# A change to a kernel

A Trainium2 kernel in Tile. Each change is traced through the code before it is run; then its result is given, and at the end why.

## The inputs

From the reference program:

~~~python
D_MODEL = 1024
BATCH = 1
SEQ = 512
DEPTH = 2
GRID_W = 64
CTX_LEN = 256
D_FF = 4 * D_MODEL
D_MIX = D_MODEL
CHUNK = 64
Q_BLOCK = 128
EPS = 1e-6
ROPE_THETA = 10000.0
GLA_H = 8
GLA_DK = D_MIX // (4 * GLA_H)
GLA_DV = D_MIX // (2 * GLA_H)
GLA_LR = 16
GLA_TAU = 16.0
ATT_H = 8
ATT_KV = 2
ATT_HD = D_MIX // (2 * ATT_H)
ML_H = 8
ML_HD = D_MIX // (2 * ML_H)
ML_D = ML_H * ML_HD
CONV_W = 3
RET_H = 8
RET_HD = D_MIX // (2 * RET_H)
RET_D = RET_H * RET_HD
AB_SIZES = (GLA_H * GLA_DK, GLA_H * GLA_DK, GLA_H * GLA_DV, GLA_H * GLA_DV, GLA_LR, GLA_LR, ATT_H * ATT_HD, ATT_KV * ATT_HD, ATT_KV * ATT_HD)
AB_IN = sum(AB_SIZES)
CD_SIZES = (ML_D, ML_D, RET_D, RET_D, RET_D, RET_D)
CD_IN = sum(CD_SIZES)
N_EVEN = (DEPTH + 1) // 2
N_ODD = DEPTH // 2
kernel_name = 'hybrid_gla_gqa_mlstm_retention_dit'
_drawn_inputs = setup_inputs
def setup_inputs(seed: int = 0) -> dict:
    key = jax.random.key(seed)
    ks = iter(jax.random.split(key, 32))
    def nrm(shape, s):
        return jax.random.normal(next(ks), shape, jnp.float32) * s
    f_bias = jnp.linspace(3.0, 6.0, ML_H, dtype=jnp.float32)
    ret_logit = jnp.log(2.0 ** (5.0 + jnp.arange(RET_H, dtype=jnp.float32)) - 1.0)
    return {
        'x': nrm((BATCH, SEQ, D_MODEL), 1.0),
        'c': nrm((BATCH, D_MODEL), 1.0),
        'ctx': nrm((BATCH, CTX_LEN, D_MODEL), 1.0),
        'c_ctx': nrm((D_MODEL,), 1.0),
        'ada_w': nrm((DEPTH, D_MODEL, 6 * D_MODEL), D_MODEL ** -0.5),
        'ada_b': nrm((DEPTH, 6 * D_MODEL), 0.02),
        'norm_g': 1.0 + nrm((DEPTH, 4, D_MODEL), 0.05),
        'w_out': nrm((DEPTH, D_MIX, D_MODEL), D_MIX ** -0.5),
        'mlp_w1': nrm((DEPTH, D_MODEL, D_FF), D_MODEL ** -0.5),
        'mlp_w2': nrm((DEPTH, D_FF, D_MODEL), D_FF ** -0.5),
        'ab_w_in': nrm((N_EVEN, D_MODEL, AB_IN), D_MODEL ** -0.5),
        'gla_w_gate': nrm((N_EVEN, 2, GLA_LR, GLA_H * GLA_DK), GLA_LR ** -0.5),
        'gla_b_gate': nrm((N_EVEN, 2, GLA_H * GLA_DK), 0.02),
        'gla_norm_g': 1.0 + nrm((N_EVEN, GLA_DV), 0.05),
        'att_qk_norm_g': 1.0 + nrm((N_EVEN, 2, ATT_HD), 0.05),
        'cd_w_in': nrm((N_ODD, D_MODEL, CD_IN), D_MODEL ** -0.5),
        'ml_conv_w': nrm((N_ODD, CONV_W, ML_D), CONV_W ** -0.5),
        'ml_conv_b': nrm((N_ODD, ML_D), 0.02),
        'ml_w_qkv': nrm((N_ODD, 3, ML_H, ML_HD, ML_HD), ML_HD ** -0.5),
        'ml_w_gate': nrm((N_ODD, 2, 3 * ML_D, 2 * ML_H), (3 * ML_D) ** -0.5),
        'ml_b_gate': jnp.concatenate([nrm((N_ODD, 2, ML_H), 0.1), f_bias + nrm((N_ODD, 2, ML_H), 0.1)], axis=-1),
        'ml_norm_g': 1.0 + nrm((N_ODD, ML_HD), 0.05),
        'ml_skip': 1.0 + nrm((N_ODD, ML_D), 0.05),
        'ret_decay_logit': ret_logit + nrm((N_ODD, 2, RET_H), 0.1),
        'ret_norm_g': 1.0 + nrm((N_ODD, RET_HD), 0.05),
    }
def setup_inputs(seed=0):
    import zlib
    import numpy as np
    out = dict(_drawn_inputs(seed))
    spreads = {}
    factors = {'gla_b_gate': 7.603,
     'att_qk_norm_g': 8.0,
     'ml_conv_b': 3.916,
     'ml_norm_g': 30.167,
     'ml_skip': 31.104,
     'ret_norm_g': 23.725,
     'gla_norm_g': 3.093}
    for name, (base, spread) in spreads.items():
        noise = np.random.default_rng([zlib.crc32(name.encode()), seed]).standard_normal(out[name].shape)
        drawn = base * np.exp(spread * noise) if base else spread * noise
        out[name] = jnp.asarray(drawn.astype(out[name].dtype))
    for name, factor in factors.items():
        out[name] = (out[name] * factor).astype(out[name].dtype)
    return out
~~~

## The kernel

This version passes the check below. Parts that the changes do not touch are left out, as marked.

~~~python
from contextlib import ExitStack, contextmanager
import numpy as np
import concourse.bass as bass
import concourse.tile as tile
from concourse import mybir
F32 = mybir.dt.float32
F32R = mybir.dt.float32r
I32 = mybir.dt.int32
AF = mybir.ActivationFunctionType
ALU = mybir.AluOpType
AX = mybir.AxisListType
PSUM = bass.MemoryType.PSUM
DRAM = bass.MemoryType.DRAM
D = 1024
NT = 6
TOK = 768
# ... lines 17 to 19 left out
def _consts():
    f = np.float32
    p = np.arange(128)
    same = (p[:, None] // 64) == (p[None, :] // 64)
    cols = {}
# ... lines 25 to 30 left out
        cols[k] = cols[k] / 16.0
    indf = np.zeros((128, 6, 11))
    indb = np.zeros((128, 6, 11))
    for c in range(12):
        t, cc = divmod(c, 2)
        sf, sb = gla_slot(c)
        if sf is not None:
            indf[64 * cc:64 * cc + 64, t, sf] = 1 / 16.0
        if sb is not None:
            indb[64 * cc:64 * cc + 64, t, sb] = 1 / 16.0
    cols["indf"] = indf.reshape(128, 66)
    cols["indb"] = indb.reshape(128, 66)
    j = p[:, None] % 64
    i = np.arange(64)[None, :]
# ... lines 45 to 55 stand in the diff
    cols["wgm"] = np.concatenate([(q == 0) | (q == 2) | (p[:, None] == 96), (q == 1) | (p[:, None] == 97)], 1) * 1.0
    n = np.arange(512)
    inv = 10000.0 ** (-np.arange(0, 32, 2, dtype=f) / f(32))
    ar = (n // 64)[:, None].astype(f) * inv.astype(f)
    ac = (n % 64)[:, None].astype(f) * inv.astype(f)
    cos = np.concatenate([np.cos(ar), np.cos(ar), np.cos(ac), np.cos(ac)], 1)
    sin = np.concatenate([-np.sin(ar), np.sin(ar), -np.sin(ac), np.sin(ac)], 1)
    cols["cos"] = cos.reshape(4, 128, 64).transpose(1, 0, 2).reshape(128, 256)
    cols["sin"] = sin.reshape(4, 128, 64).transpose(1, 0, 2).reshape(128, 256)
    k = np.arange(128)
    cols["df"] = np.maximum(k[None, :] - p[:, None], 0)
# ... lines 67 to 81 left out
def gla_slot(c):
    sf = c if c <= 10 else None
    if c < 4:
        sb = 7 + c
    else:
        sb = c - 5 if c >= 5 else None
    return sf, sb
def tile_slot(t):
    sf = t if t <= 4 else None
    if t < 2:
        sb = 3 + t
    else:
# ... lines 94 to 100 stand in the diff
_L1R_CONST = ["df", "db", "md", "rexp"]
_CORDER = _P_CONST + _L0_CONST + _ROPE + ["rsel"] + _L1M_CONST + _L1S_CONST + _L1R_CONST
def const_array():
    c = _consts()
    return np.ascontiguousarray(np.concatenate([c[k] for k in _CORDER], 1))
# ... lines 106 to 111 left out
    return off, o
PLAN = {
    "start": "tttttt",
    "gla": "GGGqGlGaaGlGqaaGGaGllaaaGqaaaGaGlGlaGqGaaa",
    "att": "QQSSSSQSSSfSVSfSSSVSfSSSVfQSSSVSSVSSSVfQfVSSVSfVSVQSSVSVSVfVSVSSVSVSSVSVSVMSVSMVSVSVSSVSVSVMVVVVVVVM",
# ... lines 117 to 122 stand in the diff
        self.tc, self.nc, self.a, self.out = tc, tc.nc, a, out
        self.n = 0
        self.coff, self.cn = const_offsets()
    def T(self, pool, shape, dt=F32, tag=None, bufs=None):
        self.n += 1
        kw = {}
        if bufs:
            kw["bufs"] = bufs
        nm = f"x{self.n}"
        return pool.tile(shape, dt, name=nm, tag=tag or nm, **kw)
    @contextmanager
    def pool(self, name, side=None, space=None, bufs=1):
# ... lines 135 to 147 left out
    def pa(self):
        return self.T(self.ps, [128, 1024], F32, tag="A", bufs=2)
    def pb(self):
        return self.T(self.ps, [128, 512], F32, tag="B", bufs=2)
    def pm(self):
        return self.T(self.ps, [128, 512], F32, tag="M", bufs=1)
    def po(self):
        return self.T(self.ps, [128, 512], F32, tag="O", bufs=1)
# ... lines 156 to 158 left out
    def big(self, pool, dt=F32, n=TOK):
        return self.T(pool, [128, 4 * n], dt, tag="big", bufs=4).rearrange("p (k n) -> p k n", k=4)
    def split(self, hi, lo, src):
        self.nc.scalar.copy(hi, src)
        self.nc.vector.tensor_tensor(out=lo, in0=src, in1=hi.bitcast(F32), op=ALU.subtract)
    def rstd(self, ss, w, n):
        nc = self.nc
        st = lambda: self.T(self.cst, [128, 16], F32, tag="st", bufs=16)[:, :w]
# ... lines 167 to 188 left out
    def ada_setup(self):
        nc = self.nc
        cc = self.T(self.cst, [16, 128])
# ... lines 192 to 199 left out
        ps = self.pb()
        nc.tensor.transpose(ps[:, :16], t, self.C["ident"][:16, :16])
        nc.vector.tensor_copy(self.sT[:, :, 0:2], ps[:, :16].rearrange("p (j k) -> p k j", j=2))
        self.mod = {}
    def ada_steps(self, layer, parts, ps):
        nc = self.nc
        W = self.a["ada_w"][layer]
        c0, nw = parts[0] * 1024, len(parts)
        n = 256 * nw
        for k in range(8):
            rs = []
            for h in range(nw):
                raw = self.T(self.w1, [128, 1024], F32, tag="raw", bufs=3)
# ... lines 213 to 220 left out
    def ada_finish(self, layer, parts, ps, n, rows):
        nc = self.nc
        raw = self.T(self.w1, [128, 1024], F32, tag="raw", bufs=3)
        bt, gm = raw[:, :n], raw[:, n:2 * n]
        nc.gpsimd.memset(bt, 0.0)
        nc.gpsimd.memset(gm, 1.0)
        cut = lambda ap: ap.rearrange("(g n) -> g n", n=n)
        off = 0.0
        for i, part in enumerate(parts):
            gain = {1: 0, 2: 1, 4: 2, 5: 3}.get(part)
            for r in rows[i]:
                nc.sync.dma_start(out=bt[r, :], in_=cut(self.a["ada_b"][layer, part * 1024:(part + 1) * 1024]))
                if gain is not None:
                    nc.sync.dma_start(out=gm[r, :], in_=cut(self.a["norm_g"][layer, gain]))
            off = 1.0 if part in (1, 4) else 0.0
        assert len(parts) == 1 or not any(p in (1, 4) for p in parts)
        nc.vector.tensor_tensor(out=bt, in0=bt, in1=ps, op=ALU.add)
# ... lines 238 to 253 stand in the diff
                                  in_=W[kk * 256:(kk + 1) * 256, c0 + x * 512:c0 + (x + 1) * 512].rearrange("(k p) n -> p k n", p=128))
# ... lines 255 to 270 stand in the diff
        j = 0 if stream == "lat" else 1
        self.nc.sync.dma_start(out=t, in_=md[j:j + 1, o:o + 1024].to_broadcast([128, 1024]))
        return t
    def startup(self, uT):
        nc = self.nc
        W = self.a["ada_w"][0]
        with self.pool("p0") as pp:
            rows = self.T(pp, [24, 128])
            nc.sync.dma_start(out=rows[0:16, :], in_=self.a["ada_b"][0, 0:2048].rearrange("(r p) -> r p", p=128))
            nc.sync.dma_start(out=rows[16:24, :], in_=self.a["norm_g"][0, 0].rearrange("(r p) -> r p", p=128))
            pt = self.pb()
# ... lines 282 to 285 left out
            w, md = {}, {}
            def tokens(t):
                xt = self.T(pp, [128, 1024], F32, tag="xt", bufs=5)
                nc.sync.dma_start(out=xt, in_=self.x_in(t))
                ss = self.T(self.cst, [128, 1], F32, tag="ss", bufs=8)
# ... lines 291 to 299 left out
            def shifts(d):
                raw = self.T(pp, [128, 8, 2, 128], F32, tag="ad", bufs=3)
# ... lines 302 to 311 left out
                pc = self.pb()
# ... lines 313 to 318 left out
            def modulate(d):
# ... lines 320 to 323 left out
                hi, lo = uT[0][d // 4][:, d % 4], uT[1][d // 4][:, d % 4]
# ... lines 325 to 336 left out
            acc = [a0[:, :512], a0[:, 512:], a1[:, :512], a1[:, 512:], self.pm(), self.po()]
# ... lines 338 to 343 left out
    def prep(self, xt, gs, sh, un, uT, col):
        nc = self.nc
        ss = self.T(self.cst, [128, 1], F32, tag="ss", bufs=8)
# ... lines 347 to 356 left out
    def post(self, y, xt, gg, jk):
        nc = self.nc
        ss = self.T(self.cst, [128, 1], F32, tag="ss", bufs=8)
# ... lines 360 to 363 left out
    def post_halves(self, ss, xt, yg, out=None):
# ... lines 365 to 373 left out
    def w_split(self, pool, n, dmas, tags=("wh", "wl"), into=None):
        raw = self.T(self.w1, [128, 1024], F32, tag="raw", bufs=3)
        dmas(raw)
        hi, lo = into or [self.T(pool, [128, 1024], F32R, tag=t) for t in tags]
        self.split(hi[:, :n], lo[:, :n], raw[:, :n])
        return hi, lo
    def w_unit(self, W, segs, kk, into=None):
        n = sum(w for _, w in segs)
        def dm(raw):
            o = 0
            for c0, w in segs:
                dst = raw[:, :2 * n].rearrange("p (k n) -> p k n", k=2)[:, :, o:o + w]
                self.nc.sync.dma_start(out=dst, in_=W[kk * 256:(kk + 1) * 256, c0:c0 + w].rearrange("(k p) n -> p k n", p=128))
                o += w
        hi, lo = self.w_split(self.w1, 2 * n, dm, into=into)
# ... lines 389 to 399 stand in the diff
    def proj_steps(self, W, segs, uT, tiles, evac, both=False, w=None):
        n = sum(w for _, w in segs)
        w = w or self.w_cols(W, segs)
        for t in tiles:
            ps = (self.pmo if both else self.pm)()
            for k in range(8):
                st = [uT[i][k // 4][:, k % 4, t * 128:(t + 1) * 128] for i in range(2)]
                self.mm3(ps[:, :n], st, w[k], k == 0, k == 7)
            evac(t, ps)
            yield
    def proj_ch(self, *args, **kw):
        for _ in self.proj_ch_steps(*args, **kw):
            pass
    def proj_ch_steps(self, W, c0, uT, lo_tok, evac, both=True):
        w = self.w_cols(W, [(c0, 512)])
        spans = [(0, 512), (512, 768)] if lo_tok == 0 else [(256, 768)]
        for fs in ((0, 1), (2, 3)):
            ps = {}
            for s0, s1 in spans:
                for f in fs:
                    if f not in ps:
                        ps[f] = self.pa() if lo_tok == 0 else self.pmo() if both else self.pm()
                    for k in range(8):
                        st = [w[k][i][:, f * 128:(f + 1) * 128] for i in range(2)]
                        mv = [uT[i][k // 4][:, k % 4, s0:s1] for i in range(2)]
# ... lines 425 to 432 left out
    def w_out_unit(self, layer, k, xw=None, into=None):
# ... lines 434 to 443 left out
    def out_proj(self, layer, ws, yT, src, dst, uT, rest, xw, tiles, tc0, shared=0):
        nc = self.nc
        W = self.a["w_out"][layer]
# ... lines 447 to 450 left out
        def proj(t):
            ps = self.pa()
            c = t * 128 - tc0
            for n in range(2):
                for k in range(8):
                    st = [yT(i, k)[:, c:c + 128] for i in range(2)]
                    mv = [ws[k][i][:, n * 512:(n + 1) * 512] for i in range(2)]
# ... lines 458 to 460 left out
        for t in tiles:
            stream = "ctx" if t < 2 else "lat"
            if stream != cur:
# ... lines 464 to 466 left out
                sh = self.bcast(rest, layer, 3, stream, *tag("sh", 1))
# ... lines 468 to 472 left out
            self.post(pss.pop(t), xt, gg, un)
            nc.sync.dma_start(out=dst(t), in_=xt)
            self.prep(xt, gs, sh, un, uT, t * 128 - tc0)
    def mlp(self, layer, uT, n, hp, hpool, yacc, xw, spans, done, side=iter(())):
# ... lines 477 to 483 stand in the diff
            return self.w_split(self.w1, 1024, lambda raw: nc.sync.dma_start(out=raw, in_=W2[f * 128:(f + 1) * 128, :]))
        def matmuls(w1, ps, s0, s1):
            for k in range(8):
                st = [w1[i][:, k * 128:(k + 1) * 128] for i in range(2)]
                mv = [uT[i][k // 4][:, k % 4, s0:s1] for i in range(2)]
                for p, c0, c1 in ps:
                    if c0 <= s0 and s1 <= c1:
                        self.mm3(p[:, s0 - c0:s1 - c0], st, mv, k == 0, k == 7)
        def wide():
            return [(self.pa(), 0, n)]
# ... lines 494 to 500 stand in the diff
                    nc.scalar.activation(out=hT[0][:, f, c0:c1], in_=h[:, c0:c1], func=AF.Square)
            if f < 3:
                nc.scalar.activation(out=hT[0][:, f], in_=h, func=AF.Square)
            for p, c0, c1 in ps:
                nc.vector.tensor_tensor(out=h[:, c0:c1], in0=h[:, c0:c1], in1=p[:, :c1 - c0], op=ALU.mult)
                if f == 3:
# ... lines 507 to 539 stand in the diff
                        st = [hT[i][:, f, t * 128:(t + 1) * 128] for i in range(2)]
                        mv = [w2[f][i][:, m * 512:(m + 1) * 512] for i in range(2)]
                        self.mm3(ps, st, mv, f == 0, f == 3)
# ... lines 543 to 558 stand in the diff
        ss = self.T(self.cst, [128, 16], F32, tag="st", bufs=16)[:, :w]
        nc.vector.tensor_reduce(out=ss, in_=scr, axis=AX.X, op=ALU.add)
        r = self.rstd(ss, w, nd)
        nc.vector.tensor_tensor(out=out, in0=o, in1=r.unsqueeze(2).to_broadcast([128, w, nd]), op=ALU.mult)
        return r
    def gla(self, ga, gqk, gv, lr, done):
        nc, C = self.nc, self.C0
        mm = nc.tensor.matmul
# ... lines 567 to 580 stand in the diff
        nc.vector.tensor_scalar(out=lo, in0=lo, scalar1=C["wgm"][:, 1:2], scalar2=None, op0=ALU.mult)
        nc.vector.scalar_tensor_tensor(out=wgr, in0=wgr.bitcast(F32), scalar=C["wgm"][:, 0:1], in1=lo, op0=ALU.mult, op1=ALU.add)
        st = self.T(ga, [128, 6, 128], F32, tag="E", bufs=1)
        nc.gpsimd.memset(st[:, :, 96:128], 0.0)
        nc.gpsimd.memset(st[:, :, 96:98], 1.0)
        for g in range(2):
            nc.scalar.copy(st[:, :, 32 * g:32 * g + 32].bitcast(F32R), lr)
        nc.vector.tensor_tensor(out=st[:, :, 64:96], in0=lr, in1=st[:, :, 0:32], op=ALU.subtract)
        pt = self.pa()
        for t in range(6):
# ... lines 591 to 600 stand in the diff
                mm(pz[:, t * 128:(t + 1) * 128], lrT[:, t * 128:(t + 1) * 128], wgr[:, p * 128:(p + 1) * 128], start=True, stop=True)
            t1 = self.T(ga, [128, 768], F32, tag="t1", bufs=2)
            lg = self.T(ga, [128, 768], F32, tag="lg", bufs=1)
            nc.scalar.activation(out=t1, in_=pz[:, :768], func=AF.Abs)
# ... lines 605 to 619 stand in the diff
            pc = cum("trif", "trib")
# ... lines 621 to 644 stand in the diff
            nc.vector.tensor_tensor(out=dec, in0=dec, in1=C["greset"], op=ALU.mult)
            D0 = self.T(ga, [128, 768], F32, tag="t1", bufs=2)
            nc.scalar.copy(D0[:, :704].rearrange("p (e s) -> p e s", s=11), dec.unsqueeze(1).to_broadcast([128, 64, 11]))
            pu = self.pa()
# ... lines 649 to 687 stand in the diff
            for h in range(2):
                nc.vector.copy_predicated(As[:, h * 384:(h + 1) * 384].rearrange("p (t i) -> p t i", i=64),
                                          C["upper"].bitcast(I32).unsqueeze(1).to_broadcast([128, 6, 64]),
                                          pA[1][:, h].rearrange("p (t i) -> p t i", i=64))
            Av = As.rearrange("p (x i) -> p x i", i=64)
            nc.vector.tensor_tensor(out=Av, in0=Av, in1=C["diag2"].unsqueeze(1).to_broadcast([128, 12, 64]), op=ALU.mult)
            po = self.pa()
            for kind in range(2):
                for x in range(12):
                    t, h = divmod(x, 2)
                    for cc in range(2):
                        c = 2 * t + cc
                        R = slice(64 * cc, 64 * cc + 64)
                        o = po[R, x * 64:(x + 1) * 64]
# ... lines 702 to 709 stand in the diff
            self.norm_heads(ov, 12, t1.rearrange("p (x i) -> p x i", i=64), gqk[p].rearrange("p (x i) -> p x i", i=64))
            done(p)
            yield
    def rope(self, eng, x, w, cos, sin, t1, nt):
        xs = lambda ap: ap.rearrange("p t h (a b c) -> p t h a b c", a=2, b=2)
        x6, t6 = xs(x), xs(t1)
        s5 = sin.rearrange("p t (a b c) -> p t a b c", a=2, b=2)
        for t in range(nt):
# ... lines 718 to 789 left out
    def attention(self, at, qs_d, kst, av, yA, fill, gating):
        nc = self.nc
        mm = nc.tensor.matmul
# ... lines 793 to 801 left out
        st = lambda: self.T(self.cst, [128, 16], F32, tag="st", bufs=16)[:, :8]
        P, rs, qs, held = [[] for _ in range(6)], [st() for _ in range(6)], [], []
# ... lines 804 to 881 left out
    def layer0(self):
        nc, a = self.nc, self.a
        uT = self.new_uT(self.r1, TOK)
        acc = self.startup(uT)
        qs_d = self.T(self.dram, [TOK, 1024])
        on_d, sg_d = self.T(self.dram, [512, TOK]), self.T(self.dram, [TOK, 512])
        W = a["ab_w_in"][0]
# ... lines 889 to 964 left out
        ws = [self.w_out_unit(0, k) for k in range(5)]
# ... lines 966 to 985 left out
                def done(t, m, y, ss):
                    stream = "ctx" if t < 2 else "lat"
                    if not mods:
                        self.next_u = self.new_uT(self.r2, TOK)
                        mods["ctx"] = [self.bcast(xw, l, part, "ctx", "xh", 3) for l, part in ((0, 5), (1, 1), (1, 0))]
                        big = self.T(self.r1, [128, 3072], F32, tag="big", bufs=4)
                        mods["lat"] = [self.bcast(None, l, part, "lat", None, tile=big[:, i * 1024:(i + 1) * 1024])
                                       for i, (l, part) in enumerate(((0, 5), (1, 1), (1, 0)))]
                    gg, gs, sh = mods[stream]
                    if m == 0:
                        cur[0:2] = [self.T(xw, [128, 1024], F32, tag=tag, bufs=3) for tag in ("xl", "xl" if t < 2 else "xh")]
                    xt, u = cur[0:2]
                    nc.vector.tensor_tensor(out=u[:, m * 512:(m + 1) * 512], in0=y, in1=gg[:, m * 512:(m + 1) * 512], op=ALU.mult)
                    if m == 0:
                        nc.sync.dma_start(out=xt, in_=self.xs1[t * 128:(t + 1) * 128, :])
                        return
                    for k in {0: (0,), 1: (1,), 3: (2,), 4: (3,)}.get(t, ()):
                        rv_weights(k)
                    self.post_halves(ss, xt, u, self.xs2[t * 128:(t + 1) * 128, :])
                    self.prep(xt, gs, sh, u, self.next_u, t * 128)
# ... lines 1006 to 1017 left out
    def spill_tok(self, c0, uT, tiles, dst, rope, both=True, w=None, pool=None):
# ... lines 1019 to 1028 left out
    def spill_ch(self, c0, uT, dst, both=True):
# ... lines 1030 to 1037 left out
        mm = nc.tensor.matmul
# ... lines 1039 to 1044 left out
        wh, wl = self.T(m1, [128, 12, 128], F32R), self.T(m1, [128, 12, 128], F32R)
        self.split(wh, wl, wraw)
        wg = self.T(m1, [128, 12, 32])
# ... lines 1048 to 1083 left out
        mm = nc.tensor.matmul
        C = self.load_consts(m2, _L1S_CONST, rows=64)
        g4 = self.T(m2, [128, 768])
        nc.scalar.copy(g4, pg[:, :768])
        ps = self.pa()
# ... lines 1089 to 1105 left out
        F, B = slice(0, 8), slice(32, 40)
# ... lines 1107 to 1149 left out
        pt = self.pa()
# ... lines 1151 to 1159 left out
        return self.T(pool, [128, 512], F32, tag="t2", bufs=10)
    def t3(self, pool):
        return self.T(pool, [128, 780], F32, tag="t3", bufs=4)
    def mlstm_pair(self, m3, p, qkv, cols, so, r_d, s_d, Xs, om_d):
        nc = self.nc
        mm = nc.tensor.matmul
        qT, kT, vT = (x[:, p] for x in qkv)
        tr = lambda dst, src: nc.tensor.transpose(dst, src, self.C["ident"])
# ... lines 1168 to 1199 left out
        P = [[None, None], [None, None]]
# ... lines 1201 to 1259 left out
        C = self.load_consts(m3, _L1R_CONST, self.t2(m3))
        lg, tmp = lt[:, 0], lt[:, 1]
# ... lines 1262 to 1285 left out
            nc.gpsimd.tensor_tensor(out=Ds[:, h4], in0=Ds[:, h4], in1=over(C["md"]), op=ALU.mult)
# ... lines 1287 to 1297 left out
        tr = lambda dst, x: nc.tensor.transpose(dst, x, self.C["ident"])
        q, k, v, qd, qdT, qkT = ld
# ... lines 1300 to 1321 left out
        mm = nc.tensor.matmul
        lam, Ds = tabs[2:4]
        qdT, qkT, kd, v = front
# ... lines 1325 to 1352 left out
        mm = self.nc.tensor.matmul
        qdT, qkT, kd, v = front
        po = self.po()
# ... lines 1356 to 1436 left out
                        tiles = [self.T(self.r2, [128, 3072], F32R, tag="big", bufs=4) for _ in range(2)]
# ... lines 1438 to 1441 left out
                        tiles = [self.T(self.r1, [128, 3072], F32R, tag="big", bufs=4) for _ in range(2)]
# ... lines 1443 to 1453 left out
        uT3.append([self.big(self.r1, F32R, 512) for _ in range(2)])
# ... lines 1455 to 1463 left out
            def done(i, m, y, ss):
                t = i + 2
                if not mods:
                    mods.append(self.bcast(xw, 1, 5, "lat", "xh", 3))
                if m == 0:
                    last[:] = [self.T(xw, [128, 1024], F32, tag="xl", bufs=3) for _ in range(2)]
                    nc.sync.dma_start(out=last[0], in_=self.xs1[t * 128:(t + 1) * 128, :])
                xt, yg = last
                (nc.gpsimd if i == 3 and m == 0 else nc.vector).tensor_tensor(out=yg[:, m * 512:(m + 1) * 512], in0=y, in1=mods[0][:, m * 512:(m + 1) * 512], op=ALU.mult)
                if m:
                    self.post_halves(ss, xt, yg, self.out[0, i * 128:(i + 1) * 128, :])
# ... lines 1475 to 1510 left out
~~~

## The check

Each version is built for the chip and then run in the instruction-level simulator with its race detector on. The run must end, and the outputs must be finite and agree with the reference within bounds. A version can fail by a data race, a semaphore race, a deadlock, NaN or inf, wrong values, a read of memory that it has not written, or a refusal by the build. The simulator fills memory that was never written with NaN and refuses most reads of bytes that still belong to an earlier tile. Tile gives a tile its slot at its first write; tiles of one tag take their slots in the order in which the code first writes them, while other ready work may be reordered; a deadlock over slots is found when the kernel is built. The race detector takes semaphore waits and drains, with what follows from them, as order. Queue order serves between TensorE's matmuls and transposes, except in the row-tile case below; on another engine it does not order a compute instruction's write after an earlier compute instruction's read, whatever the distance. It also counts as data races, when nothing orders them, two engines on one PSUM bank and 32-partition quadrant, reads included; two matmuls from different row tiles of one tiling mode into one bank and quadrant; and two Pool instructions in which different Q7 cores both read or both write the same 16 partitions, the cores being counted from each operand's start partition. A wait on an engine's compute instruction covers its earlier compute instructions. Most reads of SBUF or PSUM bytes last written under another tensor's name are refused, padding included.

## Change 1, to the kernel above

~~~diff
--- before.py
+++ after.py
@@ -45,11 +45,11 @@
     cols["diag2"] = 1.0 + (j == i)
     cols["upper"] = 1.0 * (j > i)
     reset = np.ones((128, 11))
-    for h in range(2):
-        reset[64 * h:64 * h + 32, 0] = 0
-        reset[64 * h + 32:64 * h + 64, 10] = 0
+    reset[:64, 0] = 0
+    reset[64:, 10] = 0
     cols["greset"] = reset
     q = p[:, None] // 32
+    cols["ghead"] = 1.0 * (q % 2 == np.arange(2)[None, :])
     cols["asel"] = 1.0 * (p[:, None] % 32 == np.arange(2)[None, :])
     h8 = np.arange(512)
     cols["rsel"] = 1.0 * (p[:, None] == (h8 % 128 // 64) * 4 + h8 // 128)
@@ -94,7 +94,7 @@
         sb = t - 3 if t >= 3 else None
     return sf, sb
 _P_CONST = ["ident", "asel"]
-_L0_CONST = ["trif", "trib", "sxf", "sxb", "indf", "indb", "diag2", "upper", "greset", "wgm"]
+_L0_CONST = ["trif", "trib", "sxf", "sxb", "indf", "indb", "diag2", "upper", "greset", "ghead", "wgm"]
 _ROPE = ["cos", "sin"]
 _L1M_CONST = ["gsel"]
 _L1S_CONST = ["mreset"]
@@ -117,6 +117,8 @@
     "pre": 7,
     "l1": "tPPPtPDtPPPPzPPPPLPzPPPLzzFFgULFwgULBFgwgwwwYwwMUBMMMBURBRRwR",
     "side": [1, 2, 3, 4],
+    "mlp": ["PshPsPshPsPshPshsPss", "PhPPhPPhPhP"],
+    "ahead": (2, 2),
 }
 class Kern:
     def __init__(self, tc, a, out):
@@ -238,16 +240,19 @@
         nc.vector.scalar_tensor_tensor(out=bt, in0=bt, scalar=off, in1=gm, op0=ALU.add, op1=ALU.mult)
         for i, part in enumerate(parts):
             md = self.T(self.dram, [2, 1024])
-            for j in range(2):
-                nc.sync.dma_start(out=cut(md[j]), in_=bt[rows[i][j], :])
+            for j, r in enumerate(rows[i]):
+                nc.sync.dma_start(out=cut(md[j]), in_=bt[r, :])
             self.mod[layer, part] = (md, 0)
     def ada_part(self, layer, part, pool):
         nc = self.nc
         W = self.a["ada_w"][layer]
         c0 = part * 1024
-        ps = self.pb()
+        ns = 1 if layer == 1 and part > 1 else 2
+        md = self.T(self.dram, [2, 1024])
+        held = []
         for x in range(2):
-            acc = [self.T(pool, [128, 512], F32, tag="sp", bufs=2) for _ in range(2)]
+            acc = [self.T(pool, [128, 512], F32, tag="sp", bufs=2) for _ in range(ns)]
+            held += [(j, x, acc[j]) for j in range(ns)]
             for kk in range(4):
                 raw = self.T(self.w1, [128, 1024], F32, tag="raw", bufs=3)
                 nc.sync.dma_start(out=raw.rearrange("p (k n) -> p k n", k=2),
@@ -255,16 +260,35 @@
                 yield
                 for k in range(2):
                     w = raw[:, k * 512:(k + 1) * 512]
-                    for j in range(2):
+                    for j in range(ns):
                         c = self.sT[:, 2 * kk + k, j:j + 1]
                         if kk == 0 and k == 0:
                             nc.vector.tensor_scalar(out=acc[j], in0=w, scalar1=c, scalar2=None, op0=ALU.mult)
                         else:
                             nc.vector.scalar_tensor_tensor(out=acc[j], in0=w, scalar=c, in1=acc[j], op0=ALU.mult, op1=ALU.add)
-            for j in range(2):
-                q = 32 * (2 * x + j)
-                nc.tensor.matmul(ps[q:q + 32, :], self.ones, acc[j], start=True, stop=True)
-        self.ada_finish(layer, [part], ps, 512, [[slice(32 * j, 128, 64) for j in range(2)]])
+            if len(held) == 2:
+                ps = self.pb()
+                for i, (_, _, r) in enumerate(held):
+                    nc.tensor.matmul(ps[32 * i:32 * i + 32, :], self.ones, r, start=True, stop=True)
+                self.ada_rows(layer, part, ps, [(y * 512, j) for j, y, _ in held], md)
+                held = []
+        self.mod[layer, part] = (md, 0)
+    def ada_rows(self, layer, part, ps, rows, md):
+        nc = self.nc
+        raw = self.T(self.w1, [128, 1024], F32, tag="raw", bufs=3)
+        bt, gm = raw[:64, :512], raw[:64, 512:]
+        nc.gpsimd.memset(bt, 0.0)
+        nc.gpsimd.memset(gm, 1.0)
+        gain = {1: 0, 2: 1, 4: 2, 5: 3}.get(part)
+        for i, (c, _) in enumerate(rows):
+            r = slice(32 * i, 32 * i + 1)
+            nc.sync.dma_start(out=bt[r], in_=self.a["ada_b"][layer:layer + 1, part * 1024 + c:part * 1024 + c + 512])
+            if gain is not None:
+                nc.sync.dma_start(out=gm[r], in_=self.a["norm_g"][layer, gain:gain + 1, c:c + 512])
+        nc.vector.tensor_tensor(out=bt, in0=bt, in1=ps[:64], op=ALU.add)
+        nc.vector.scalar_tensor_tensor(out=bt, in0=bt, scalar=1.0 if part in (1, 4) else 0.0, in1=gm, op0=ALU.add, op1=ALU.mult)
+        for i, (c, j) in enumerate(rows):
+            nc.sync.dma_start(out=md[j:j + 1, c:c + 512], in_=bt[32 * i:32 * i + 1])
     def bcast(self, pool, layer, part, stream, tag, bufs=1, tile=None):
         md, o = self.mod[layer, part]
         t = self.T(pool, [128, 1024], F32, tag=tag, bufs=bufs) if tile is None else tile
@@ -389,11 +413,11 @@
         return [(hi[:, j * n:(j + 1) * n], lo[:, j * n:(j + 1) * n]) for j in range(2)]
     def w_cols(self, W, segs):
         return [x for kk in range(4) for x in self.w_unit(W, segs, kk)]
-    def mm3(self, out, st, mv, start, stop):
+    def mm3(self, out, st, mv, start, stop, partial=False):
         mm = self.nc.tensor.matmul
-        mm(out, st[0], mv[0], start=start, stop=False)
-        mm(out, st[0], mv[1], start=False, stop=False)
-        mm(out, st[1], mv[0], start=False, stop=stop)
+        mm(out, st[0], mv[0], start=start, stop=False, skip_group_check=partial)
+        mm(out, st[0], mv[1], start=False, stop=False, skip_group_check=partial)
+        mm(out, st[1], mv[0], start=False, stop=stop, skip_group_check=partial)
     def proj_tok(self, *args, **kw):
         for _ in self.proj_steps(*args, **kw):
             pass
@@ -477,7 +501,8 @@
         nc = self.nc
         W1, W2 = self.a["mlp_w1"][layer], self.a["mlp_w2"][layer]
         nt = n // 128
-        def load1(f, pool=xw, tags=("xh", "xl")):
+        half = n // 2
+        def load1(f, pool=self.w1, tags=("wh", "wl")):
             return self.w_split(pool, 1024, lambda raw: nc.sync.dma_start(
                 out=raw.rearrange("p (k n) -> p k n", k=8), in_=W1[:, f * 128:(f + 1) * 128].rearrange("(k p) n -> p k n", p=128)), tags)
         def load2(f):
@@ -494,7 +519,8 @@
         def evac(f, ps, hT):
             h = self.T(hpool, [128, n], F32, tag="h", bufs=1)
             if f == 3:
-                ps = [(p[:, a - c0:b - c0], a, b) for p, c0, c1 in ps for a, b in ((0, 256), (256, n))]
+                ps = [(p[:, max(a, c0) - c0:min(e, c1) - c0], max(a, c0), min(e, c1)) for a, e in ((0, 256), (256, n))
+                      for p, c0, c1 in ps if max(a, c0) < min(e, c1)]
             for p, c0, c1 in ps:
                 nc.scalar.activation(out=h[:, c0:c1], in_=p[:, :c1 - c0], func=AF.Relu)
                 if f == 3:
@@ -507,33 +533,129 @@
                     nc.vector.tensor_tensor(out=hT[1][:, f, c0:c1], in0=h[:, c0:c1], in1=hT[0][:, f, c0:c1].bitcast(F32), op=ALU.subtract)
             if f < 3:
                 nc.vector.tensor_tensor(out=hT[1][:, f], in0=h, in1=hT[0][:, f].bitcast(F32), op=ALU.subtract)
-        def hidden(b):
-            hT = [self.big(r, F32R, n) for r in hp]
-            w2, f = [], 0
+        def weights2(b):
+            def block(x, y, tag):
+                r = self.T(xw, [128, 1024], F32, tag=tag, bufs=3).rearrange("p (f n) -> p f n", f=2)
+                nc.sync.dma_start(out=r, in_=W2[b * 512 + x * 256:b * 512 + x * 256 + 256, y * 512:(y + 1) * 512].rearrange("(f p) n -> p f n", p=128))
+                return r
+            sub = lambda out, x, y: nc.gpsimd.tensor_tensor(out=out, in0=x, in1=y, op=ALU.subtract)
+            def pair(x):
+                hi, lo = [self.T(self.w1, [128, 1024], F32R, tag=t).rearrange("p (f n) -> p f n", f=2) for t in ("wh", "wl")]
+                self.split(hi, lo, x)
+                return hi, lo
+            b11, b21, b12, b22 = block(0, 0, "xh"), block(1, 0, "xh"), block(0, 1, "xh"), block(1, 1, "xl")
+            t3 = self.T(xw, [128, 1024], F32, tag="xl", bufs=3).rearrange("p (f n) -> p f n", f=2)
+            sub(t3, b22, b12)
+            sub(b12, b12, b11)
+            yield pair(b11)
+            sub(b11, b22, b12)
+            yield pair(b21)
+            sub(b21, b21, b11)
+            for x in (b11, b12, t3, b21, b22):
+                yield pair(x)
+        def values2(hh, ring):
+            a11, a12, a21, a22 = (hh[:, f:f + 2, c:c + half] for c in (0, half) for f in (0, 2))
+            k = [0]
+            def pair(x, between=()):
+                c = k[0] % 4
+                k[0] += 1
+                hi, lo = [r[:, c].rearrange("p (f n) -> p f n", f=2) for r in ring]
+                if between:
+                    v = self.T(hpool, [128, n], F32, tag="h", bufs=1).rearrange("p (f n) -> p f n", f=2)
+                    op(v, *x)
+                    x = v
+                    nc.scalar.copy(hi, x)
+                    for out, i0, i1, o in between:
+                        op(out, i0 or x, i1 or x, o)
+                    op(lo, x, hi.bitcast(F32), ALU.subtract)
+                else:
+                    self.split(hi, lo, x)
+                return hi, lo
+            op = lambda out, x, y, o: nc.vector.tensor_tensor(out=out, in0=x, in1=y, op=o)
+            yield pair(a11)
+            yield pair(a12)
+            op(a21, a11, a21, ALU.subtract)
+            yield pair((a22, a21, ALU.subtract), ((a11, None, a11, ALU.add), (a12, a12, None, ALU.subtract)))
+            for x in (a11, a21, a22, a12):
+                yield pair(x)
+        def evac2(f, ps, hh):
+            ps = [(p[:, max(a, c0) - c0:min(e, c1) - c0], max(a, c0), min(e, c1)) for a, e in ((0, half), (half, n))
+                  for p, c0, c1 in ps if max(a, c0) < min(e, c1)] if f == 3 else [(p[:, :c1 - c0], c0, c1) for p, c0, c1 in ps]
+            h = self.T(hpool, [128, n], F32, tag="h", bufs=1)
+            for p, c0, c1 in ps:
+                nc.scalar.activation(out=h[:, c0:c1], in_=p, func=AF.Relu)
+                nc.vector.tensor_tensor(out=hh[:, f, c0:c1], in0=h[:, c0:c1], in1=p, op=ALU.mult)
+        half_banks = lambda: [(self.pb(), 0, 512)] + ([(self.pb(), 512, n)] if n > 512 else [])
+        def hidden2(b):
+            hh = self.big(hp[0], F32, n)
+            ring = [self.big(hp[1], F32R, n) for _ in range(2)]
+            wp, vp = weights2(b), values2(hh, ring)
+            ws, vs, f = [], [], 0
+            group[b] = ws, vs, wp, vp
             if b == 0:
                 f = 3 if n > 512 else 4
-                w1 = [load1(x) for x in range(3)] + [load1(x, self.w1, ("wh", "wl")) for x in range(3, f)]
+                w1 = [load1(x) for x in range(f)]
                 o, m = [(self.po(), 0, 512)], (self.pm(), 512 if n > 512 else 0, n)
                 ps = [o + [m], wide(), wide()] if n > 512 else [o, wide(), wide(), [m]]
                 for s in spans[0]:
                     for x in range(f):
                         matmuls(w1[x], ps[x], *s)
                 for x in range(f):
-                    w2.append(load2(x))
-                    evac(x, ps[x], hT)
+                    evac2(x, ps[x], hh)
+                vs.append(next(vp))
+                yield
             for f in range(f, 4):
                 w1 = load1(b * 4 + f)
-                w2.append(load2(b * 4 + f))
-                ps = wide()
+                ps = half_banks()
                 for s in spans[1]:
                     matmuls(w1, ps, *s)
-                next(side, None)
+                evac2(f, ps, hh)
+                if f == 1:
+                    vs.append(next(vp))
+                yield
+        def second2(b):
+            ht = nt // 2
+            ws, vs, wp, vp = group.pop(b)
+            banks = []
+            for i, (c, start) in enumerate(((0, 1), (1, 1), (0, 0), (1, 1), (0, 0), (0, 0), (1, 0))):
+                while len(ws) < min(i + PLAN["ahead"][0], 7):
+                    ws.append(next(wp))
+                while len(vs) < min(i + PLAN["ahead"][1], 7):
+                    vs.append(next(vp))
+                if i < 2:
+                    p = self.pa()
+                    banks.append([p[:, :512], p[:, 512:]] + ([(self.pm, self.po)[i]()] if ht > 2 else []))
+                acc, w, v = banks[c], ws[i], vs[i]
+                for j in range(ht):
+                    for f in range(2):
+                        self.mm3(acc[j], [v[x][:, f, j * 128:(j + 1) * 128] for x in range(2)], [w[x][:, f] for x in range(2)], bool(start) and f == 0, f == 1, True)
+                th, ch, new = ((0, 0, 1), (0, 0, 0), (0, 1, 1), (1, 1, 1), (1, 1, 0), (1, 0, 1), (0, 1, 0))[i]
+                for j in range(ht):
+                    dst = yacc2(th * ht + j)[:, ch * 512:(ch + 1) * 512]
+                    if b == 0 and new:
+                        nc.scalar.copy(dst, acc[j])
+                    else:
+                        nc.vector.tensor_tensor(out=dst, in0=dst, in1=acc[j], op=ALU.add)
+                yield
+        group = {}
+        ys = []
+        def yacc2(t):
+            while len(ys) <= t:
+                ys.append(yacc(len(ys)))
+            return ys[t]
+        def hidden(b, hT):
+            hT += [self.big(r, F32R, n) for r in hp]
+            for f in range(4):
+                w1 = load1(b * 4 + f)
+                ps = half_banks()
+                for s in spans[1]:
+                    matmuls(w1, ps, *s)
                 evac(f, ps, hT)
-            return hT, w2
+                yield
         def second(b, hT, w2):
             for t in range(nt):
                 y = yacc(t)
-                ss = self.T(self.cst, [128, 2], F32, tag="ss2", bufs=4) if b == 7 else None
+                ss = self.T(self.cst, [128, 2], F32, tag="ss2", bufs=4)
                 for m in range(2):
                     ps = self.pmo()
                     for f in range(4):
@@ -543,16 +665,18 @@
                     if m == 0 and t in PLAN["side"]:
                         next(side, None)
                     dst = y[:, m * 512:(m + 1) * 512]
-                    if b == 0:
-                        nc.scalar.copy(dst, ps)
-                    else:
-                        nc.vector.tensor_tensor(out=dst, in0=dst, in1=ps, op=ALU.add)
-                    if b == 7:
-                        jk = self.T(hpool, [128, n], F32, tag="h", bufs=1)[:, :512]
-                        nc.scalar.activation(out=jk, in_=dst, func=AF.Square, accum_out=ss[:, m:m + 1])
-                        done(t, m, dst, ss)
-        for b in range(8):
-            second(b, *hidden(b))
+                    nc.vector.tensor_tensor(out=dst, in0=dst, in1=ps, op=ALU.add)
+                    jk = self.T(hpool, [128, n], F32, tag="h", bufs=1)[:, :512]
+                    nc.scalar.activation(out=jk, in_=dst, func=AF.Square, accum_out=ss[:, m:m + 1])
+                    done(t, m, dst, ss)
+        hT = []
+        for _ in hidden2(0):
+            next(side, None)
+        for b in range(7):
+            steps = {"h": hidden2(b + 1) if b < 6 else hidden(7, hT), "P": second2(b), "s": side}
+            for c in PLAN["mlp"][0 if n > 512 else 1]:
+                next(steps[c], None)
+        second(7, hT, [load2(28 + f) for f in range(4)])
     def norm_heads(self, o, w, scr, out, nd=64):
         nc = self.nc
         nc.scalar.activation(out=scr, in_=o, func=AF.Square)
@@ -567,14 +691,14 @@
         wg = self.T(ga, [128, 512], F32, tag="As", bufs=1)
         wgr = self.T(ga, [128, 512], F32R)
         nc.gpsimd.memset(wg, 0.0)
-        wv = wg.rearrange("p (x d c) -> p x d c", d=2, c=32)
+        wv = wg.rearrange("p (x d n) -> p x d n", d=2, n=64)
         for d in range(2):
             for g in range(3):
                 nc.sync.dma_start(out=wv[32 * g + 16 * d:32 * g + 16 * d + 16, :, d, :],
-                                  in_=self.a["gla_w_gate"][0, d].rearrange("r (x c) -> r x c", c=32))
+                                  in_=self.a["gla_w_gate"][0, d].rearrange("r (x n) -> r x n", n=64))
             for r in (96, 97):
                 nc.sync.dma_start(out=wv[r:r + 1, :, d, :],
-                                  in_=self.a["gla_b_gate"][0, d:d + 1].rearrange("r (x c) -> r x c", c=32))
+                                  in_=self.a["gla_b_gate"][0, d:d + 1].rearrange("r (x n) -> r x n", n=64))
         lo = self.T(ga, [128, 512], F32, tag="t1", bufs=2)
         nc.scalar.copy(wgr, wg)
         nc.vector.tensor_tensor(out=lo, in0=wg, in1=wgr.bitcast(F32), op=ALU.subtract)
@@ -591,10 +715,10 @@
             nc.tensor.transpose(pt[:, t * 128:(t + 1) * 128], st[:, t], self.C["ident"])
         lrT = self.T(ga, [128, 768], F32R)
         nc.scalar.copy(lrT, pt[:, :768])
-        Xs = [(self.T(ga, [128, 768]), self.T(ga, [128, 256])) for _ in range(2)]
-        for X, XC in Xs:
-            nc.gpsimd.memset(X, 0.0)
-            nc.gpsimd.memset(XC, 0.0)
+        X, XC = self.T(ga, [128, 708]), self.T(ga, [128, 256])
+        nc.gpsimd.memset(X, 0.0)
+        nc.gpsimd.memset(XC, 0.0)
+        xc = XC.rearrange("p (e c) -> p e c", c=4)
         for p in range(4):
             pz = self.pa()
             for t in range(6):
@@ -605,15 +729,15 @@
             nc.scalar.activation(out=t1, in_=t1, func=AF.Exp, scale=-1.0)
             nc.scalar.activation(out=t1, in_=t1, func=AF.Ln, bias=1.0)
             nc.vector.scalar_tensor_tensor(out=lg, in0=pz[:, :768], scalar=0.0, in1=t1, op0=ALU.min, op1=ALU.subtract)
-            lgv = lg.rearrange("p (x d c) -> p x d c", d=2, c=32)
+            lgv = lg.rearrange("p (t d n) -> p t d n", d=2, n=64)
             def cum(cf, cb):
                 pc = self.pa()
                 for d, cm in enumerate((cf, cb)):
                     mm(pc[:, d * 512:d * 512 + 384], C[cm], lgv[:, :, d, :], start=True, stop=True)
-                return pc.rearrange("p (d n) -> p d n", d=2)[:, :, :384].rearrange("p d (x c) -> p d x c", c=32)
+                return pc.rearrange("p (d n) -> p d n", d=2)[:, :, :384].rearrange("p d (t n) -> p d t n", n=64)
             def expo(ps4, sign, tag):
                 e = self.T(ga, [128, 768], F32, tag=tag, bufs=1)
-                ev = e.rearrange("p (x d c) -> p d x c", d=2, c=32)
+                ev = e.rearrange("p (t d n) -> p d t n", d=2, n=64)
                 for d in range(2):
                     nc.scalar.activation(out=ev[:, d], in_=ps4[:, d], func=AF.Exp, scale=sign)
                 return e
@@ -621,24 +745,26 @@
             E = expo(pc, 1.0, "E")
             Ei = expo(pc, -1.0, "Ei")
             Ek = expo(cum("sxf", "sxb"), 1.0, "Ek")
-            gqkv = gqk[p].rearrange("p (q t h c) -> p q (t h) c", q=2, h=2, c=32)
+            gqkv = gqk[p].rearrange("p (q t n) -> p q t n", q=2, n=64)
             for e, s in ((E, 0), (Ei, 1), (Ek, 1)):
-                ev = e.rearrange("p (x d c) -> p x d c", d=2, c=32)
-                nc.vector.tensor_tensor(out=ev, in0=ev, in1=gqkv[:, s].unsqueeze(2).to_broadcast([128, 12, 2, 32]), op=ALU.mult)
+                ev = e.rearrange("p (t d n) -> p t d n", d=2, n=64)
+                nc.vector.tensor_tensor(out=ev, in0=ev, in1=gqkv[:, s].unsqueeze(2).to_broadcast([128, 6, 2, 64]), op=ALU.mult)
             tr = []
-            for e, tag in ((E, "qdT"), (Ei, "kiT")):
+            for e in (E, Ei):
                 pt = self.pa()
                 for t in range(6):
                     nc.tensor.transpose(pt[:, t * 128:(t + 1) * 128], e[:, t * 128:(t + 1) * 128], self.C["ident"])
-                o = self.T(ga, [128, 768], F32, tag=tag, bufs=1)
-                nc.scalar.copy(o, pt[:, :768])
-                tr.append(o)
-            qdT, kiT = tr
+                tr.append(pt)
+            qdT = [self.T(ga, [128, 768], F32, tag=f"qdT{h}", bufs=1) for h in range(2)]
+            for h in range(2):
+                nc.scalar.activation(out=qdT[h], in_=tr[0][:, :768], func=AF.Copy, scale=C["ghead"][:, h:h + 1])
+            kiT = self.T(ga, [128, 768], F32, tag="kiT", bufs=1)
+            nc.scalar.copy(kiT, tr[1][:, :768])
             yield
             pd = self.pb()
             for t in range(6):
                 for g in range(4):
-                    ind = C["indf" if g % 2 == 0 else "indb"][:, t * 11:(t + 1) * 11]
+                    ind = C["indf" if g < 2 else "indb"][:, t * 11:(t + 1) * 11]
                     mm(pd[32 * g:32 * g + 32, :11], lg[:, t * 128 + 32 * g:t * 128 + 32 * g + 32], ind, start=t == 0, stop=t == 5)
             dec = self.T(self.cst, [128, 16], F32, tag="st", bufs=16)[:, :11]
             nc.scalar.activation(out=dec, in_=pd[:, :11], func=AF.Exp)
@@ -649,39 +775,36 @@
             for c in range(12):
                 t, cc = divmod(c, 2)
                 for g in range(4):
-                    s = gla_slot(c)[g % 2]
+                    s = gla_slot(c)[g // 2]
                     if s is None:
                         continue
                     s0 = (s % 2) * 512 + (s // 2) * 64
                     mm(pu[32 * g:32 * g + 32, s0:s0 + 64], Ek[64 * cc:64 * cc + 64, t * 128 + 32 * g:t * 128 + 32 * g + 32],
-                       gv[p][64 * cc:64 * cc + 64, t * 128 + (g // 2) * 64:t * 128 + (g // 2) * 64 + 64], start=True, stop=True)
+                       gv[p][64 * cc:64 * cc + 64, t * 128 + (g % 2) * 64:t * 128 + (g % 2) * 64 + 64], start=True, stop=True)
             U = self.T(ga, [128, 768], F32, tag="Ei", bufs=1)
             for b in range(2):
                 n = 6 - b
                 nc.scalar.copy(U[:, :704].rearrange("p (e s) -> p s e", s=11)[:, b::2],
                                pu[:, b * 512:b * 512 + n * 64].rearrange("p (s e) -> p s e", s=n))
-            for h in range(2):
-                X, XC = Xs[h]
-                for d in range(2):
-                    r = slice(64 * h + 32 * d, 64 * h + 32 * d + 32)
-                    xc = XC[r].rearrange("p (e c) -> p e c", c=4)
-                    if d == 0:
-                        nc.vector.tensor_tensor_scan(out=X[r, 0:704], data0=D0[r, :704], data1=U[r, :704], initial=0.0, op0=ALU.mult, op1=ALU.add)
-                        nc.gpsimd.tensor_copy(xc[:, :, 1:4], X[r, 0:704].rearrange("p (e s) -> p e s", s=11)[:, :, 0:3])
-                    else:
-                        nc.vector.tensor_tensor_scan(out=X[r, 3:707][:, ::-1], data0=D0[r, :704][:, ::-1], data1=U[r, :704][:, ::-1],
-                                                     initial=0.0, op0=ALU.mult, op1=ALU.add)
-                        nc.gpsimd.tensor_copy(xc[:, :, 0:3], X[r, 3:707].rearrange("p (e s) -> p e s", s=11)[:, :, 8:11])
+            for d in range(2):
+                r = slice(64 * d, 64 * d + 64)
+                if d == 0:
+                    nc.vector.tensor_tensor_scan(out=X[r, 0:704], data0=D0[r, :704], data1=U[r, :704], initial=0.0, op0=ALU.mult, op1=ALU.add)
+                    nc.gpsimd.tensor_copy(xc[r, :, 1:4], X[r, 0:704].rearrange("p (e s) -> p e s", s=11)[:, :, 0:3])
+                else:
+                    nc.vector.tensor_tensor_scan(out=X[r, 3:707][:, ::-1], data0=D0[r, :704][:, ::-1], data1=U[r, :704][:, ::-1],
+                                                 initial=0.0, op0=ALU.mult, op1=ALU.add)
+                    nc.gpsimd.tensor_copy(xc[r, :, 0:3], X[r, 3:707].rearrange("p (e s) -> p e s", s=11)[:, :, 8:11])
             yield
             pA = []
             for d in range(2):
                 pa = self.pa()
                 for t in range(6):
                     for h in range(2):
-                        g = slice(32 * (2 * h + d), 32 * (2 * h + d) + 32)
+                        g = slice(32 * (2 * d + h), 32 * (2 * d + h) + 32)
                         for cc in range(2):
                             s = slice(t * 128 + cc * 64, t * 128 + cc * 64 + 64)
-                            mm(pa[64 * cc:64 * cc + 64, h * 512 + t * 64:h * 512 + t * 64 + 64], kiT[g, s], qdT[g, s], start=True, stop=True)
+                            mm(pa[64 * cc:64 * cc + 64, h * 512 + t * 64:h * 512 + t * 64 + 64], kiT[g, s], qdT[h][g, s], start=True, stop=True)
                 pA.append(pa.rearrange("p (h n) -> p h n", h=2)[:, :, :384])
             As = self.T(ga, [128, 768], F32, tag="As", bufs=1)
             nc.scalar.copy(As.rearrange("p (h n) -> p h n", h=2), pA[0])
@@ -702,8 +825,8 @@
                         if kind == 0:
                             mm(o, As[R, (h * 6 + t) * 64:(h * 6 + t) * 64 + 64], gv[p][R, t * 128 + h * 64:t * 128 + h * 64 + 64], start=x in (0, 8), stop=False)
                         else:
-                            st = Xs[h][0][:, c - 1:c + 693:11] if c >= 4 else Xs[h][1].rearrange("p (e c) -> p e c", c=4)[:, :, c]
-                            mm(o, qdT[:, t * 128 + cc * 64:t * 128 + cc * 64 + 64], st, start=False, stop=x in (7, 11))
+                            st = X[:, c - 1:c + 693:11] if c >= 4 else xc[:, :, c]
+                            mm(o, qdT[h][:, t * 128 + cc * 64:t * 128 + cc * 64 + 64], st, start=False, stop=x in (7, 11))
             yield
             t1 = self.T(ga, [128, 768], F32, tag="t1", bufs=2)
             ov = po[:, :768].rearrange("p (x i) -> p x i", i=64)
~~~

### Trace

1. Hunks.
- Constants: `greset` rows regrouped by direction; `ghead` [128,2] added to `_L0_CONST`; PLAN gains "mlp", "ahead".
- `ada_part`/`ada_rows`: `ns` streams, tags "sp", "raw", a `pb` tile per pair, `md` in DRAM.
- `mm3`: `skip_group_check` flag.
- `load1` defaults to `w1` tags "wh"/"wl"; `evac` re-cuts spans.
- New `weights2` ("xh", "xl", "wh", "wl"), `values2` (tags "big", "h"), `evac2`, `hidden2`, `second2` (A, M, O banks). `hidden` becomes a generator; `second` serves b=7 only; new driver loop.
- `gla`: columns ordered (d, h, c), `qdT` per head, one `X`/`XC`.

2. Is the seven-product scheme right? `weights2` yields B11, B21, T2=B22−T1, T1=B12−B11, T3=B22−B12, B21−T2=−T4, B22. `values2` yields A11, A12, S2=A22−(A11−A21), S1=S2+A11, S3=A11−A21, A22, S4=A12−S2. The products are M1, M2, M6, M5, M7, −M4, M3.
- i=0: set 0 starts, M1 to C11.
- i=1: set 1 starts, C11+=M2.
- i=2: set 0 holds M1+M6, to C12.
- i=3: set 1 restarts, M5 to C22.
- i=4: set 0 gains M7, added to C22.
- i=5: set 0 gains −M4, to C21.
- i=6: set 1 holds M5+M3, added to C12.

These are the Winograd sums, and `new` marks each quadrant's first write at b=0. Each `acc[j]` is a whole bank, so a start clears no other group's bits. The Trainium skill, PSUM — Partial Sum Buffer, allows a synchronised read of a partial sum inside a group. The algebra holds.

3. Ring reuse inside one b: `c = k[0] % 4`. Pair 4 enters slot 0 at i=3, pair 5 slot 1 at i=4, pair 6 slot 2 at i=5. Those slots were last read at i=0, 1, 2, earlier in code order on the same tile, so Tile orders the writes.

4. PSUM slots. `second2` holds both A slots and, for ht=3, M and O. `half_banks` and `ada_part` use B only, and `ada_part` no longer keeps `ps` over a `yield`. The b=0 banks are freed by `evac2` before `second2(0)`. No cycle arises here.

5. How many "big" slots can the MLP have? The call to `mlp`, `new_uT` and the pool openings are left out. Per partition, from printed lines:
- `r1` and `r2` each hold `[128, 3072]` ×4 B ×4 bufs = 48 KiB, 96 KiB together.
- "raw" takes 12 KiB.
- Five `w_out_unit` pairs live together in `ws` take 40 KiB, if they come through `w_split`'s "wh"/"wl"; the four pairs of `w_cols` give 32 KiB at least.
- "xh"/"xl" take 24 KiB and "h" 3 KiB.

The floor is 167 KiB. A further 48 KiB, for a third "big" pool or a separate `uT`, gives 215 KiB before constants and `yacc`. The Trainium skill, SBUF — State Buffer, gives about 208 KiB usable. So layer 0 has eight slots. `uT[i][k // 4]` is four [128,4,768] tiles, read by `matmuls` through f=3 of `hidden(7)`. At most four slots remain for `hp`.

6. Trips b=0..5 with four free slots. At the start of a trip `hh(b)` and two `ring(b)` tiles are live. The string begins "Psh": the first h writes `hh(b+1)`, the fourth slot, then frees its "h" tile. The second h runs `vs.append(next(vp))`, whose `ring(b+1)` writes find no slot. They hold no "h" tile, and P3..P6 of `second2(b)` first-write no "big" tile. So `hh(b)` is released after pair 6 and `ring(b)` after P6, and the blocked writes go ahead. These trips schedule if all four slots are free, two of them open to `hh`.

7. Trip b=6, where h is `hidden(7, hT)`. The code order is P0, s, h(f=0), P1. Live tiles are `hh(6)` and `ring(6)`×2. In `evac(0, ...)`:
- `h = self.T(hpool, [128, n], F32, tag="h", bufs=1)` takes the only "h" slot.
- `activation(out=hT[0][:, f], in_=h, func=AF.Square)` takes the fourth "big" slot.
- `tensor_tensor(out=hT[1][:, f], in0=h, ...)` needs a fifth and is the last reader of `h`.

Can a "big" tile be released first? P1 asks for `min(1 + 2, 7)` = 3 pairs. The third pair has `between`, so it allocates `v = self.T(hpool, ..., tag="h", bufs=1)`. Tiles of one tag are first written in code order, so `v` follows `h` and waits for its release. `hh(6)` is read and written by the operations on `v`. `ring(6)` receives `hi` and `lo` from `v`. `uT` is needed for f=1..3, whose `evac` also needs "h".

The cycle is: `hT[1]` waits for a "big" slot, every holder waits for `v` or a later "h" tile, those wait for `h`, and `h` waits for the `hT[1]` write. A split of two free slots per pool gives the same result, since `hp[1]` is filled by the ring. One pool with four free slots does too. In steps 6 the "h" tile was freed without a ring write; `evac` lacks that release.

8. Ada. With `ns=2`, `held` flushes per x with rows (x·512, 0) and (x·512, 1). With `ns=1` it flushes once with (0,0) and (512,0), and both accumulators fit `bufs=2`. The matmuls fill `ps[0:64]`, which is what `ps[:64]` reads. `bt` and `gm` are memset first. `md[1]` stays unwritten for layer 1, parts 2..5. The printed `self.bcast(xw, 1, 5, "lat", ...)` reads row 0; layer 1's `out_proj` tiles are left out.

9. GLA.
- Transposed rows are 64d+32h+c, so group g has d=g//2 and h=g%2, matching `g < 2`, `[g // 2]`, `(g % 2) * 64` and `2 * d + h`.
- `ghead` zeroes the other head's rows, so the 128-row product with the shared `X` keeps head h alone.
- `X` is 708 wide; writes reach column 706 and c=11 reads `10:704:11`.
- In `pu`, forward slot c lies in bank c%2 on quadrants 0–1; backward slots 7+c or c−5 lie in the other bank on quadrants 2–3. Each bank and quadrant sees one row tile `cc`.
- In `pA`, h picks both bank and row group.
- SBUF gains one 3 KiB `qdT` and loses one `X`/`XC` pair.
- On a Copy activation with a pointer scale under this builder, and on `skip_group_check`, the Trainium skill does not say.

10. Weighing. The arithmetic, the PSUM use, ada and GLA close. The slot cycle of step 7 follows from code order and does not depend on timing; it rests on the bound of four free "big" slots from step 5, formed from printed sizes. A builder refusal of the operands in step 9 is possible but has no support in the printed lines. The forecast is a deadlock over the "big" and "h" slots at b=6 of layer 0's MLP, found when the kernel is built.

Verdict before the run: it deadlocks (chance of passing: 17 in 100).

### Result

The version deadlocked.

~~~text
DeadlockException: Deadlock detected!
Tile x1258_8126 (needed by I-8127, InstTensorTensor from kernel.py::574) is waiting for a slot of tag 'h' of pool 'h0' (bufs=1); all of that tag's slots are held by x1255_8113.
Tile x1249_8056 (needed by I-8119, InstTensorTensor from kernel.py::535) is waiting for a slot of tag 'big' of pool 'r1' (bufs=4); all of that tag's slots are held by x1182_7530, x1183_7531, x1184_7532, x1248_8055.
Tile x1279_8362 (needed by I-8364, InstTensorCopy from kernel.py::164) is waiting for a slot of tag 'wh' of pool 'w1' (bufs=5); all of that tag's slots are held by x1256_8121, x1261_8155, x1269_8245, x1271_8272, x1274_8301.
Tile x1276_8305 (needed by I-8307, InstMatmult from kernel.py::418) is waiting for a slot of tag 'B' of pool 'ps' (bufs=2); all of that tag's slots are held by x1266_8188, x1267_8189.
Tile x1293_8491 (needed by I-8492, InstDMACopy from kernel.py::509) is waiting for a slot of tag 'raw' of pool 'w1' (bufs=3); all of that tag's slots are held by x1281_8389, x1287_8479, x1290_8485.
If the tiles on a line above must be live at the same time, raise bufs= for their tag or give some of them another tag.
  line 1630, in kernel: with tile.TileContext(nc) as tc:
~~~

## Trying a fix

Step 7 found it: x1255 is the `h` of `evac(0, ...)`, x1258 the later `v`, and x1249 is `hT[1]`, shut out of `r1` by x1182 to x1184 and x1248. A repair must emit P1, with `v`, before the first h; both PLAN strings need it.

~~~diff
--- before.py
+++ after.py
@@ -118,5 +118,5 @@
     "l1": "tPPPtPDtPPPPzPPPPLPzPPPLzzFFgULFwgULBFgwgwwwYwwMUBMMMBURBRRwR",
     "side": [1, 2, 3, 4],
-    "mlp": ["PshPsPshPsPshPshsPss", "PhPPhPPhPhP"],
+    "mlp": ["PsPshPshPsPshPshsPss", "PPhPhPPhPhP"],
     "ahead": (2, 2),
 }
~~~

With P1 first, `v` is released before `evac(0, ...)` takes "h". Value pairs 3 to 6 need no "h" tile, and their ring slots wait only for P0 to P2, so `hh(6)` is released and `hT[1]` gets its slot. Both strings keep seven P and four h, the first its nine s. The risk is another cycle over "wh", "B" or "raw", or a fault in the left-out parts or GLA hidden so far; success is the likelier outcome. Chance of passing: 72 in 100.

The patched version passed the check.

The run confirms that tracing P1 before the first h on every trip frees the slots; the patched version was not run on a chip. It cures the fault. "A repair must" is too strong: a separate tag for `v` would also break the printed cycle. "Both PLAN strings need it" was no message's finding: layer 1's `mlp` call is left out, so its string is a guess, untested alone. The first h loses its place ahead of P1 on trips 0 to 5 too.

## Why change 1 failed

The rule that decides comes in part from the check, which says that tiles of one tag take their slots in code order; besides, a slot comes free only after its tile's last use. So the last reader of a `bufs=1` tile may not wait for a slot whose holders need the next tile of that tag. The earlier kernel had the same `hT` writes for `f < 3`, but `second(b, *hidden(b))` traced them after the previous `second`, and the earlier `hT` holders needed no "h" tile.

On a chip. The build stops while the instructions are being ordered, so no program exists and nothing reaches a chip.

The trace in hindsight. Step 7 decided it, and its finding holds. Step 5 rested on left-out lines (`new_uT`, the pool openings, the `mlp` call); the message bears out its bound, with all four holders in `r1`, bufs=4, and pool 'h0' likely means layer 0. Step 6 rested on that bound; the patched version builds, so these trips schedule, though with P1 traced before the first h. Step 8 rested partly on layer 1's left-out `out_proj` tiles. The patched version keeps the pointer-scale Copy, `skip_group_check` and the unwritten `md[1]`, so the builder and simulator accept them; on a chip, not run.

To carry over. When a step string interleaves two generators that share pool tags, count the live tiles per tag on each kind of trip, the one where the producer changes included. Check whether a write that waits for a slot is also the last reader of a `bufs=1` tile that the slot holders need next.
